# A change to a kernel

A Trainium2 kernel in raw Bass. Each change is traced through the code before it is run; then its result is given, and at the end why.

## The inputs

From the reference program:

~~~python
D_MODEL = 1024
BATCH = 1
SEQ = 256
DEPTH = 1
N_HEADS_DIL = 6
N_HEADS_MOBA = 6
N_HEADS_MEM = 4
N_HEADS_MIX = N_HEADS_DIL + N_HEADS_MOBA + N_HEADS_MEM
HEAD_DIM = D_MODEL // N_HEADS_MIX
W_DIL = N_HEADS_DIL * HEAD_DIM
W_MOBA = N_HEADS_MOBA * HEAD_DIM
W_MEM = N_HEADS_MEM * HEAD_DIM
MIX_WIDTH = W_DIL + W_MOBA + W_MEM
IN_WIDTH = 3 * W_DIL + 3 * W_MOBA + W_MEM
DIL_CONFIGS = ((128, 1), (512, 4), (2048, 16))
BAND_BLOCK = 128
MOBA_BLOCK = 256
MOBA_TOPK = 3
MOBA_QBLOCK = 128
MEM_LEN = 256
PEER_HEADS = 8
PEER_NKEYS = 128
PEER_EXPERTS = PEER_NKEYS * PEER_NKEYS
PEER_TOPK = 16
PEER_DKEY = 256
PEER_CHUNK = 128
RMS_EPS = 1e-6
NEG_INF = -1e30
DEPTH_2 = 2
CHUNK = 64
Q_BLOCK = 128
EPS = 1e-6
HEAD_DIM_2 = 64
FOX_HEADS = 8
FOX_W = FOX_HEADS * HEAD_DIM_2
SB_HEADS = 8
SB_W = SB_HEADS * HEAD_DIM_2
MLA_HEADS = 8
MLA_Q_RANK = 384
MLA_KV_RANK = 256
MLA_NOPE = 64
MLA_ROPE = 32
MLA_V = 64
MLA_W = MLA_HEADS * MLA_V
ROPE_BASE = 10000.0
N_BRANCH = 3
def setup_inputs(seed=0):
    out = dict(first_inputs(seed))
    for name, value in second_inputs(seed + 1).items():
        if name != "x":
            out[name + "_2"] = value
    return out
def setup_inputs(seed=0):
    import zlib
    import numpy as np
    out = dict(_drawn_inputs(seed))
    spreads = {}
    factors = {'qg_dil': 4.753,
     'kg_dil': 4.646,
     'qg_moba': 3.911,
     'kg_moba': 4.167,
     'qg_mem': 4.331,
     'kg_mem': 3.908,
     'g_memtok': 3.229,
     'og_dil': 3.725,
     'og_moba': 3.534,
     'og_mem': 4.26,
     'g_ffn': 2.944,
     'g_mix_2': 2.832,
     'b_ada_2': 5.403,
     'g_mla_q_2': 8.0,
     'w_mla_uq_2': 2.874,
     'g_mla_kv_2': 8.0}
    for name, (base, spread) in spreads.items():
        noise = np.random.default_rng([zlib.crc32(name.encode()), seed]).standard_normal(out[name].shape)
        drawn = base * np.exp(spread * noise) if base else spread * noise
        out[name] = jnp.asarray(drawn.astype(out[name].dtype))
    for name, factor in factors.items():
        out[name] = (out[name] * factor).astype(out[name].dtype)
    return out
~~~

## The kernel

This version passes the check below. Parts that the changes do not touch are left out, as marked.

~~~python
import math
from contextlib import ExitStack
import numpy as np
import concourse.bass as bass
from concourse import mybir
F32 = mybir.dt.float32
F32R = mybir.dt.float32r
U32 = mybir.dt.uint32
I32 = mybir.dt.int32
ALU = mybir.AluOpType
ACT = mybir.ActivationFunctionType
AX_X = mybir.AxisListType.X
P = 128
D = 1024
DC = D // P
S = 256
# ... lines 17 to 30 left out
AHEAD = 48
# ... lines 32 to 41 left out
L_QL, L_KVL, L_F, L_KR, L_FQK, L_FV, L_SQK, L_SV, L_UQ, L_UK, L_UV, L_GATE, L_WO, L_OUT, L_FFN, L_SLOTS = (
# ... lines 43 to 67 left out
UNITS = [(r // 2, 2 * k + r % 2) for k in range(4) for r in range(6)]
NUNIT = len(UNITS)
def nth_soft(u):
    return sum(br != BREAK for br, _ in UNITS[:u])
def nth_break(u):
    return sum(br == BREAK for br, _ in UNITS[:u])
# ... lines 74 to 129 left out
def build(nc, stream, consts, early, vecs, x_in, mem_in, keys_in, pos_in, cond_in, sel_in, ada_in, out):
    with ExitStack() as ctx:
        def sb(name, shape, dt=F32):
            return ctx.enter_context(nc.sbuf_tensor(name, shape, dt))
        def sem(name):
            return ctx.enter_context(nc.semaphore(name))
# ... lines 136 to 157 left out
        root, rstd = roots[:, 0, :], roots[:, 1, :]
        act2 = sb("act2", [P, 2, S])
        wgt2 = sb("wgt2", [P, 2, S])
# ... lines 161 to 163 left out
        class Cut:
            def __init__(self):
                self.at = 0
            def __call__(self, *shape):
                n = int(np.prod(shape))
# ... lines 169 to 192 left out
        cut.at = AHEAD * S
# ... lines 194 to 197 left out
        cut.at = qry_at
# ... lines 199 to 202 left out
        cut.at = query_end
# ... lines 204 to 216 left out
        G = arena[:, :].rearrange("p (i t) -> p i t", i=NKEY)
# ... lines 218 to 223 left out
        cut.at = shared_end
# ... lines 225 to 231 left out
        prod = cut(1, S)
# ... lines 233 to 245 left out
        merged = lq
        lk_first = cond[:, :].rearrange("p (a b) -> p a b", a=4)
        lk_last = nc.alloc_sbuf_tensor_at("latent_keys", [P, 4, S], F32, offset=w_at)
        ones = cut(S)
        def lk(h, rows):
            return lk_first[rows, h, :] if h < 4 else lk_last[rows, h - 4, :]
# ... lines 252 to 305 left out
        max_ready = sem("max_ready")
        exp_done = sem("exp_done")
        prob_ready = sem("prob_ready")
        pt_full = sem("probsT_full")
        pt_copied = sem("probsT_copied")
        pv_full = sem("pv_full")
        out_taken = sem("head_pair_taken")
        mix_full = sem("mix_full")
        mix_taken = sem("mix_taken")
        cand_exp = sem("cand_shifted")
        gate_exp = sem("gate_exp_done")
        picks_ready = sem("picks_ready")
        hot_ready = sem("row_one_hots_ready")
        col_ready = sem("first_column_one_hots_ready")
        col_last = sem("last_column_one_hots_ready")
        turn_full = sem("picks_turned")
        turn_out = sem("picks_evicted")
        pg_scaled = sem("pick_grid_scaled")
        pg_full = sem("pick_grid_full")
        pg_out = sem("pick_grid_evicted")
        ada_loaded = [sem(f"ada_late{i}_loaded") for i in range(6)]
        half_begun = sem("half_slot_begun")
        hi_ready = sem("high_parts_ready")
        lo_ready = sem("low_parts_ready")
        usplit_ready = sem("normed_parts_ready")
        ada_used = sem("ada_used")
        ada_early_loaded = [sem(f"ada_early{i}_loaded") for i in range(8)]
        ada_early_used = sem("ada_early_used")
        rows_set = sem("forget_rows_of_ones_set")
        cum_moved = sem("forget_sums_moved")
        mod_ready = sem("mod_ready")
        acc_zero = sem("acc_zero")
        a_full = sem("expert_act_full")
        gelu_done = sem("gelu_done")
        w_ready = sem("expert_weight_ready")
        y_step = sem("expert_sum_step")
        y_taken = sem("sums_taken")
        turn_ready = sem("angles_ready")
        rope_ready = sem("rope_tables_ready")
        f_ready = sem("forget_logs_ready")
        cum_ready = sem("cum_ready")
        cq_ready = sem("latents_normed")
        rot_ready = sem("rotated_ready")
        gate_ready = sem("gates_ready")
        x_chunk = sem("residual_chunk_ready")
        sq_chunk = sem("squared_chunk_ready")
        wide_sum = sem("wide_square_sum_ready")
        wide_root = sem("wide_root_ready")
        u_chunk = sem("normed_chunk_ready")
        uhi_chunk = sem("normed_high_chunk_ready")
        ulo_chunk = sem("normed_low_chunk_ready")
        latent_sq = sem("latent_squares_ready")
        latent_sum = sem("latent_sums_ready")
        latent_root = sem("latent_root_ready")
        mhi_chunk = sem("merged_high_chunk_ready")
        mlo_chunk = sem("merged_low_chunk_ready")
        act_zero = sem("ffn_zero_ready")
        abs_ready = sem("abs_z_ready")
        ln_ready = sem("sb_logs_ready")
        sp_ready = sem("softplus_ready")
        c_full = sem("suffix_full")
# ... lines 367 to 372 stand in the diff
        up_full = sem("ffn_up_full")
        h_ready = sem("ffn_hidden_ready")
        d_step = sem("ffn_down_step")
        fin_ready = sem("final_ready")
        stored = sem("stored")
        block = ctx.enter_context(nc.Block())
        heads1 = ([(h // 2, 3 + h // 2, h, False, v_dil, h) for h in range(6)]
                  + [(12 + h // 2, 14 + h // 2, None, True, v_mem, h) for h in range(4)]
                  + [(6 + h // 2, 9 + h // 2, 6 + h, False, v_moba, h) for h in range(6)])
        def layer_col(n):
            return V_LAYER + n
        @block.sync
        def _(sp):
            for k in range(4):
                sp.dma_start(xT[:, 2 * k:2 * k + 2, :], x_in[:, 2 * k:2 * k + 2, :]).then_inc(x_loaded[k], 16)
            for s in range(2):
                sp.dma_start(ring[:, s, :], stream[s]).then_inc(loaded[s], 16)
            sp.dma_start(memT, mem_in).then_inc(mem_loaded, 16)
            for s in range(2, RING):
                sp.dma_start(ring[:, s, :], stream[s]).then_inc(loaded[s], 16)
            sp.dma_start(erl, early).then_inc(early_loaded, 16)
            sp.dma_start(cst[:, 512:C_KEEP], consts[:, 512:C_KEEP]).then_inc(cst_loaded, 16)
            sp.dma_start(cond[:, :], cond_in).then_inc(cond_loaded, 16)
            sp.dma_start(pos_i[:, :], pos_in).then_inc(pos_loaded, 16)
            nfirst = (S_PEER // RING) - 1
            for n in range(RING, 5 * RING):
                sp.wait_ge(slot_begun, n + 2 - RING)
                row = FIRST_ROWS[n] if n < S_OUT1 else n
                sp.dma_start(ring[:, n % RING, :], stream[row]).then_inc(loaded[n % RING], 16)
            with sp.Fori(5, 1 + nfirst) as it:
                for s in range(RING):
                    sp.wait_ge(slot_begun, it * RING + (s + 2 - RING))
                    sp.dma_start(ring[:, s, :], stream[it * RING + s]).then_inc(loaded[s], 16)
            sp.wait_ge(mix_taken, M_OUT1)
            sp.dma_start(keysT, keys_in).then_inc(keys_loaded, 16)
            def refill(it, s, row):
                sp.wait_ge(slot_begun, it * RING + (s + 2 - RING))
                sp.dma_start(ring[:, s, :], stream[row]).then_inc(loaded[s], 16)
            def row_of(n):
                if n < S_PEER or n > S_PEER + 2 * AHEAD:
                    return n
                if n < S_PEER + AHEAD:
                    return S_PEER + max(0, 2 * (n - S_PEER) - 1)
                if n < S_PEER + 2 * AHEAD:
                    return S_PEER + 2 * (n - S_PEER - AHEAD + 1)
                return S_PEER + 2 * AHEAD - 1
            first, turned, last = S_PEER // RING, (S_PEER + AHEAD) // RING, (S_PEER + 2 * AHEAD) // RING
            for s in range(RING):
                refill(first, s, row_of(first * RING + s))
            with sp.Fori(first + 1, turned) as it:
                for s in range(RING):
                    refill(it, s, it * (2 * RING) + (2 * s - S_PEER - 1))
            for s in range(RING):
                refill(turned, s, row_of(turned * RING + s))
            with sp.Fori(turned + 1, last) as it:
                for s in range(RING):
                    refill(it, s, it * (2 * RING) + (2 * s + 2 - S_PEER - 2 * AHEAD))
            for s in range(RING):
                refill(last, s, row_of(last * RING + s))
            with sp.Fori(last + 1, S_LAYER // RING) as it:
                for s in range(RING):
# ... lines 434 to 444 left out
        def _(pe):
# ... lines 446 to 619 left out
            def zero_sums():
                pe.wait_ge(acc_zero, 1)
                for b in range(4):
                    pe.matmul(bank[4 + b][:, :], act2[:, 0, 0:P], cst[:, C_IDENT:C_IDENT + 512],
# ... lines 624 to 698 left out
            with pe.Fori(0, NLAYER) as l:
# ... lines 700 to 744 left out
                for j in range(8):
                    project(L_FQK + j, LT_FQK + j)
# ... lines 747 to 779 left out
                def unit_scores(u):
                    br, h = UNITS[u]
# ... lines 782 to 784 left out
                    if br == BREAK:
# ... lines 786 to 789 left out
                    if br == LATENT and h == 0:
                        pe.wait_ge(rot_ready, l + 1)
                    for qt, keys, col in ((0, P, 0), (1, S, P)):
                        rows = slice(qt * P, (qt + 1) * P)
                        if br == FOX:
# ... lines 795 to 799 left out
                def unit_turn(u):
# ... lines 801 to 803 left out
                    elif UNITS[u - 2][0] == BREAK:
# ... lines 805 to 820 left out
                def unit_values(u):
                    br, h = UNITS[u]
                    if br == BREAK:
# ... lines 824 to 826 left out
                    else:
                        a = nth_soft(u)
                        pe.wait_ge(pt_copied, soft0 + (HEADS1 + a + 1))
                        v, pt, done = f_v if br == FOX else m_v, pt_sb[:, a % 2, :], pv_full
# ... lines 831 to 846 left out
                def branch_out(jj):
                    pe.wait_ge(mix_taken, mixed + (M_OUT1 + jj - 1))
                    y = jj // 8 * 4
                    passes(LH_WO + jj, before,
                           lambda c: (bank[4 + jj % 2][:, 0:S], c % 4 == 0, c % 4 == 3),
                           lambda c: y_hi[:, y + c % 4, :], lambda c: y_lo[:, y + c % 4, :]).then_inc(mix_full, 1)
                pe.wait_ge(out_taken, l * (NUNIT // 2) + (8 + NUNIT // 2))
                for jj in range(24):
                    branch_out(jj)
# ... lines 856 to 888 left out
                for b in range(4):
                    pe.matmul(bank[4 + b][:, :], wgt2[:, 1, 0:P], cst[:, C_IDENT:C_IDENT + 512],
# ... lines 891 to 903 left out
        def _(act):
            def evict(t, dst, more=0, func=ACT.Copy, scale=1.0, bias=0.0, width=S, rows=P, cols=None):
                act.wait_ge(tile_full, more + (t + 1))
                src = bank[t % 2][0:rows, 0:width]
                return act.activation(dst, src, func, scale=scale, bias=bias).then_inc(tile_out, 1)
            def square(dst, src, scale=D ** -0.5):
                return act.activation(dst, src, ACT.Square, scale=scale)
            def root_of(dst, src, scale=1.0):
                return act.activation(dst, src, ACT.Sqrt, scale=scale, bias=small[:, 0:1])
# ... lines 913 to 921 left out
            root_of(root[:, 0:S], bank[2][:, 0:S]).then_inc(x_root, 1)
# ... lines 923 to 931 left out
            def pair_root(p):
# ... lines 933 to 935 left out
                act.activation(root[:, :], bank[6 + p % 2][:, :], ACT.Sqrt, scale=1.0 / HD,
                               bias=small[:, 0:1]).then_inc(proot_ready, 1)
            for j in range(W_IN_QK + MEM_K):
                evict(T_QK + j, qk[:, j, :])
                if j == 1:
                    act.wait_ge(mem_sum, 1)
                    root_of(wgt2[:, 0, :], bank[2][:, 0:S]).then_inc(mem_root, 1)
# ... lines 943 to 969 left out
            for a in range(16 + 2):
# ... lines 971 to 984 left out
                if a == 16:
                    act.wait_ge(og_sum, 2)
                    root_of(root[:, 0:S], bank[5][:, 0:S], 1.0 / 384).then_inc(og_root, 1)
                    root_of(root[:, S:2 * S], bank[5][:, S:2 * S], 1.0 / 256).then_inc(og_root, 1)
# ... lines 989 to 991 left out
            root_of(wgt2[:, 0, :], bank[4][:, 0:S], 1.0 / 384).then_inc(og_root, 1)
# ... lines 993 to 996 left out
            root_of(root[:, 0:S], bank[0][:, 0:S]).then_inc(p_root, 1)
# ... lines 998 to 1007 left out
            def gelu(i, more, dst=None):
# ... lines 1009 to 1011 left out
                act.activation(act2[:, i % 2, :] if dst is None else dst, bank[i % 2][:, 0:S], ACT.Gelu)\
# ... lines 1013 to 1107 left out
            def square_root(dst, src, scale):
                return act.activation(dst, src, ACT.Sqrt, scale=scale, bias=small[:, 0:1])
            def take_wide_root(w):
                act.wait_ge(wide_sum, w)
                square_root(root[:, 0:S], bank[2][:, 0:S], 1.0).then_inc(wide_root, 1)
# ... lines 1113 to 1115 left out
            with act.Fori(0, NLAYER) as l:
                tiles = l * L_TILES
                def ev(t, dst, **kw):
                    return evict(T_LAYER + t, dst, tiles, **kw)
# ... lines 1120 to 1131 left out
                def ev_heads(t, dst, scale=1.0):
                    act.wait_ge(tile_full, tiles + (T_LAYER + t + 1))
                    for i in range(2):
                        m = act.activation(dst[i], bank[t % 2][i * HD:(i + 1) * HD, 0:S], ACT.Copy, scale=scale)
                    m.then_inc(tile_out, 1)
                def evict_slot(k):
                    if k < L_KVL:
                        ev(LT_QL + k, qlT[:, k, :])
                    elif k < L_F:
                        ev(LT_KVL + k - L_KVL, kvlT[:, k - L_KVL, :])
                    elif k == L_F:
                        ev(LT_F, fb[0:8, 0, :], rows=8, func=ACT.Identity, bias=small[0:8, 1:2])
                    elif k < L_FQK:
                        ev(LT_KR + k - L_KR, kr_raw[:, k - L_KR, :])
                    elif k < L_FV:
                        dst, h = (fq, 2 * (k - L_FQK)) if k - L_FQK < 4 else (fk, 2 * (k - L_FQK - 4))
                        ev_heads(LT_FQK + k - L_FQK, [dst[0:HD, h + i, :] for i in range(2)],
                                 SCALE if k - L_FQK < 4 else 1.0)
                    elif k == L_SQK - 1:
                        for tt in range(2):
                            ev(LT_FV + tt, f_v[:, tt, :], width=512)
                    elif L_SQK <= k < L_SV:
                        ev(LT_SQK + k - L_SQK, sqk[:, k - L_SQK, :], scale=SCALE if k - L_SQK < 4 else 1.0)
                    elif k == L_UQ - 1:
                        for tt in range(2):
                            ev(LT_SV + tt, s_v[:, tt, :], width=512)
                for k in range(1, L_UQ + 1):
# ... lines 1159 to 1163 left out
                    if k == L_FQK:
                        act.wait_ge(latent_sum, l + 1)
                        square_root(root[:, 0:S], bank[2][:, 0:S], 1.0 / 384)
                        square_root(root[:, S:2 * S], bank[2][:, S:2 * S], 1.0 / 256).then_inc(latent_root, 1)
                        act.preload_act_table_set("natural_log_exp_and_others")
                    if k == L_FQK + 9:
                        act.wait_ge(cum_ready, l + 1)
                        act.dma_start(fk[HD:HD + 1, :, :], ncum[0:8, 1, :]).then_inc(cum_moved, 16)
                    if k == L_FQK + 4:
# ... lines 1173 to 1179 left out
                for j in range(2):
                    ev(LT_UQ + 4 + j, act2[:, j, :], scale=MLA_SCALE)
                for j in range(2):
                    ev(LT_UQ + 6 + j, wgt2[:, j, :], scale=MLA_SCALE)
# ... lines 1184 to 1236 left out
                for br in range(3):
                    g = gates[:, 8 * br:8 * br + 8, :].rearrange("p a b -> p (a b)")
                    act.activation(g, g, ACT.Sigmoid).then_inc(gate_ready, 1)
                    for h in (2 * br + 3, 2 * br + 4):
                        weight_high(LH_WO + h)
                act.preload_act_table(ACT.Sqrt)
                def merged_high(c):
                    act.wait_ge(merged_ready, l * DC + (c + 1))
                    act.activation(m_hi[:, c, :], merged[:, c, :], ACT.Copy).then_inc(mhi_chunk, 1)
# ... lines 1246 to 1248 left out
                        merged_high(h - 19)
                for c in (5, 6, 7):
                    if c < 7:
                        weight_high(LH_OUT + c - 5)
                    merged_high(c)
                for j in range(8):
                    weight_high(LH_OUT + 2 * j + 2)
                    if j:
                        square_chunk(j - 1, wide + DC)
                    if j < 7:
                        weight_high(LH_OUT + 2 * j + 3)
                weight_high(LH_FFN + 1)
                square_chunk(DC - 1, wide + DC)
                take_wide_root(l * L_WIDE + 2)
                act.preload_act_table(ACT.Silu)
                weight_high(LH_FFN + 2)
                for c in range(DC):
                    high_chunk(c, wide + DC, vec[:, 24 + c:25 + c])
                weight_high(LH_FFN + 3)
                def silu(f, more):
                    act.wait_ge(g_full, more + (f + 1))
                    if f >= 2:
                        act.wait_ge(h_ready, more + (f - 1))
                    act.activation(act2[:, f % 2, :], bank[2 * (f % 2)][:, 0:S], ACT.Silu).then_inc(silu_done, 1)
                before = l * L_HALVES + (PEER_HALVES + LH_FFN)
                def ffn_high(k, it=0):
                    split_slot(S_LAYER + L_FFN + k, k, uses + it, before + it * 12)
                for k in range(2, 5):
                    ffn_high(k)
                    if k in (2, 4):
                        silu(k // 2 - 1, l * FT)
                with act.Fori(0, (FT - 2) // 2) as it:
                    for r in (2, 3):
                        for k in range(3 * r - 1, 3 * r + 2):
                            ffn_high(k, it)
                        silu(r, l * FT + it * 2)
                ffn_high(3 * FT - 1)
            act.preload_act_table(ACT.Sqrt)
            for c in range(DC):
                square_chunk(c, NLAYER * L_WIDE * DC)
            take_wide_root(NLAYER * L_WIDE + 1)
        @block.gpsimd
        def _(pool):
            def low_half(n, h, before):
                pool.wait_ge(hi_ready, before + (h + 1))
                pool.tensor_tensor(part_lo[:, h % 4, :], ring[:, n % RING, (h % 2) * 512:(h % 2 + 1) * 512],
                                   part_hi[:, h % 4, :], ALU.subtract).then_inc(lo_ready, 1)
            with pool.Fori(0, AHEAD // 6) as it:
                for r in range(6):
                    for h in (2 * r, 2 * r + 1):
                        low_half(S_PEER + r, h, it * 12)
            def column_hots(q, it):
                pool.wait_ge(pg_full, it * 4 + (q + 1))
                for t in (0, 1):
                    at = it * 16 + q * 4 + t
                    m = pool.tensor_scalar(hot_j[:, q, t, :], cst[:, C_IOTA:C_IOTA + P], pickT[:, 1, at:at + 1], None,
                                           ALU.is_equal)
                m.then_inc(col_ready, 1)
            pool.wait_ge(turn_out, 1)
            for it in range(S // 16):
                for q in range(4):
                    column_hots(q, it)
# ... lines 1311 to 1316 stand in the diff
                return v.scalar_tensor_tensor(dst, src, gain, r, ALU.mult, ALU.mult).then_inc(done, 1)
            v.memset(small[:, :], EPS)
            v.drain().then_inc(bias_ready, 1)
            v.wait_ge(vec_loaded, 16)
            for lo, n in ((0, 3), (6, 3), (12, 2)):
                g = vec[:, V_GQK + lo:V_GQK + lo + n]
                v.tensor_scalar(g, g, SCALE, None, ALU.mult)
            for k in range(4):
                v.wait_ge(x_loaded[k], 16)
            v.wait_ge(x_root, 1)
            v.reciprocal(rstd[:, 0:S], root[:, 0:S])
            v.drain()
            for c in range(DC):
                normed(uT[:, c, :], xT[:, c, :], vec[:, V_GMIX + c:V_GMIX + c + 1], rstd[:, 0:S], x_normed)
            v.wait_ge(early_loaded, 16)
            v.wait_ge(cst_loaded, 16)
            for p in range(9):
                if p < 8:
                    v.wait_ge(tile_out, T_QK + 2 * p + 2)
                    pair = qk[:, 2 * p:2 * p + 2, :].rearrange("p a b -> p (a b)")
                    v.tensor_tensor(pairsq[:, p, :], pair, pair, ALU.mult).then_inc(psq_ready, 1)
                if p == 0:
                    v.wait_ge(mem_root, 1)
                    v.reciprocal(wgt2[:, 1, :], wgt2[:, 0, :])
                    v.drain()
                    for c in range(DC):
                        m = v.scalar_tensor_tensor(memT[:, c, :], memT[:, c, :], vec[:, V_GMEM + c:V_GMEM + c + 1],
                                                   wgt2[:, 1, :], ALU.mult, ALU.mult)
                    m.then_inc(mem_normed, 1)
                if p < 6:
                    v.scalar_tensor_tensor(bias[:, p, :], erl[:, E_DIST:E_DIST + 384], DIL_SLOPES[p],
                                           erl[:, E_LOGM:E_LOGM + 384], ALU.mult, ALU.add)
                    v.scalar_tensor_tensor(bias[:, 6 + p, :], erl[:, E_DIST:E_DIST + 384], MOBA_SLOPES[p],
                                           cst[:, C_CAUS:C_CAUS + 384], ALU.mult, ALU.add)
                if p >= 1:
                    v.wait_ge(proot_ready, p)
                    v.reciprocal(rstd[:, :], root[:, :]).then_inc(pnorm_ready, 1)
                    v.drain()
                    for j in range(2):
                        t = 2 * (p - 1) + j
                        v.scalar_tensor_tensor(qk[:, t, :], qk[:, t, :], vec[:, V_GQK + t:V_GQK + t + 1],
                                               rstd[:, j * S:(j + 1) * S], ALU.mult, ALU.mult)
                    v.drain()
            v.drain().then_inc(pnorm_ready, 1)
            def modulation_early(n):
                if n < 8:
                    v.wait_ge(cond_ready, 1)
                v.wait_ge(ada_early_loaded[n % 8], 16 * (n // 8 + 1))
                w = ada_early[:, n % 8, :]
                v.tensor_tensor_reduce(w, w, cond[:, :], 1.0, 0.0, ALU.mult, ALU.add,
                                       mod[:, 0, n:n + 1]).then_inc(ada_early_used, 1)
            def top(a):
                v.wait_ge(score_full, a + 1)
                if a >= 3:
                    v.wait_ge(exp_done, a - 2)
                v.memset(small[:, 63:64], 0.0)
                _, _, at, full, _, _ = heads1[a]
                mx = small[:, 24 + 2 * (a % 3):26 + 2 * (a % 3)]
                b = bank[2 + a % 2]
                if full:
                    v.tensor_copy(sc_sb[:, a % 3, :], b[:, :])
                    m = v.tensor_reduce(mx, b[:, :].rearrange("p (q k) -> p q k", q=2), AX_X, ALU.max)
                else:
                    for qt, lo, hi in ((0, 0, P), (1, P, 384)):
                        m = v.tensor_tensor_reduce(sc_sb[:, a % 3, lo:hi], b[:, lo:hi], bias[:, at, lo:hi],
                                                   1.0, LOWEST, ALU.add, ALU.max, mx[:, qt:qt + 1])
# ... lines 1383 to 1386 left out
            def normalise(a):
                v.wait_ge(exp_done, a + 1)
                r = small[:, 32 + 2 * (a % 3):34 + 2 * (a % 3)]
                v.reciprocal(r, small[:, 16 + 2 * (a % 3):18 + 2 * (a % 3)])
# ... lines 1391 to 1413 left out
            for g, (r, src, pairs) in enumerate(((rstd[:, 0:S], root[:, 0:S], (0, 1, 2)),
                                                 (rstd[:, S:2 * S], root[:, S:2 * S], (3, 4)),
                                                 (wgt2[:, 1, :], wgt2[:, 0, :], (5, 6, 7)))):
                v.wait_ge(og_root, g + 1)
                v.reciprocal(r, src)
                v.drain()
                group_normed(r, pairs)
            for j in range(M_OUT1):
                v.wait_ge(mix_full, j + 1)
                v.tensor_tensor(xT[:, j, :], bank[j][:, 0:S], xT[:, j, :], ALU.add).then_inc(mix_taken, 1)
            v.wait_ge(p_root, 1)
            v.reciprocal(rstd[:, 0:S], root[:, 0:S])
            v.drain()
            for c in range(DC):
                normed(uT[:, c, :], xT[:, c, :], vec[:, V_GFFN + c:V_GFFN + c + 1], rstd[:, 0:S], p_normed)
            v.memset(act2[:, 0, 0:P], 0.0).then_inc(acc_zero, 1)
# ... lines 1430 to 1438 left out
            for k in range(2):
                r = tab[:, k, :]
                v.tensor_scalar(kf, ang, 1.0 / (2 * math.pi), 0.25 if k == 0 else 0.0, ALU.mult, ALU.add)
                v.drain()
                v.tensor_scalar(kf, kf, MAGIC, None, ALU.add)
# ... lines 1444 to 1446 left out
                v.scalar_tensor_tensor(r, kf, -6.28125, ang, ALU.mult, ALU.add)
                v.drain()
                v.scalar_tensor_tensor(r, kf, -0.0019340515136718750, r, ALU.mult, ALU.add)
                v.drain()
                v.scalar_tensor_tensor(r, kf, -(2 * math.pi - 6.28125 - 0.0019340515136718750), r, ALU.mult, ALU.add)
                v.drain()
                if k == 0:
                    v.tensor_scalar(r, r, math.pi / 2, None, ALU.add)
# ... lines 1455 to 1481 left out
            for tt in range(2):
# ... lines 1483 to 1487 left out
                v.tensor_tensor(cnd,
                                topv[:, tt, 0:8, :].unsqueeze(3).to_broadcast([P, 8, 16, 16]),
                                topv[:, tt, 8:16, :].unsqueeze(2).to_broadcast([P, 8, 16, 16]), ALU.add)
# ... lines 1491 to 1507 left out
                for side in range(2):
# ... lines 1509 to 1515 left out
                    v.tensor_reduce(picks[:, side, tt, :], eq3, AX_X, ALU.add)
# ... lines 1517 to 1519 left out
            v.tensor_reduce(gsum.rearrange("p a b -> p (a b)"), bests.rearrange("p a b c -> p (a b) c"), AX_X, ALU.add)
            v.drain()
            v.reciprocal(gsum, gsum)
# ... lines 1523 to 1533 left out
            def scale_grid(q, it):
                v.wait_ge(pg_full, it * 4 + (q + 5))
                part = G[:, 0:AHEAD, bass.ds(it * 16 + q * 4, 4)]
                v.tensor_tensor(part, bank[q][:, :].rearrange("p (t i) -> p i t", t=4)[:, 0:AHEAD, :], part,
# ... lines 1538 to 1561 left out
            def weigh(i, more, gi):
                v.wait_ge(gelu_done, more + (i + 2))
                v.wait_ge(y_step, more + (i - 1))
                v.tensor_tensor(wgt2[:, i % 2, :], act2[:, i % 2, :], gi, ALU.mult)
                v.drain()
                split_weights(wgt2[:, i % 2, :], i)
# ... lines 1568 to 1571 left out
            def modulation(r, it):
                v.wait_ge(ada_loaded[r], it * 16 + 16)
                w = ada_late[:, r, :]
                v.tensor_tensor_reduce(w, w, cond[:, :], 1.0, 0.0, ALU.mult, ALU.add,
# ... lines 1576 to 1601 left out
                    weigh(AHEAD + r + 2, it * 6, G[:, bass.ds(it * 6 + AHEAD + r + 2, 1), :].rearrange("p a b -> p (a b)"))
                keep_modulation(it * 6 + ADA_EARLY)
            with v.Fori(turns, (NKEY - AHEAD - 2) // 6) as it:
                for r in range(6):
                    low_parts(k0 + 2 * r + 4, it)
                    low_parts(k0 + 2 * r + 5, it)
                    weigh(AHEAD + r + 2, it * 6, G[:, bass.ds(it * 6 + AHEAD + r + 2, 1), :].rearrange("p a b -> p (a b)"))
            for l in range(NLAYER):
                vl = V_LAYER + l * VL_COLS
                v.tensor_tensor(mod[:, l, :], mod[:, l, :], vec[:, vl + VL_BADA:vl + VL_BADA + ADA], ALU.add)
                v.drain()
                for k, (col, gv) in enumerate(((8, VL_GMIX), (32, VL_GFFN))):
                    v.scalar_tensor_tensor(gmod[:, l, 8 * k:8 * k + 8], mod[:, l, col:col + 8], 1.0,
                                           vec[:, vl + gv:vl + gv + 8], ALU.add, ALU.mult)
            v.wait_ge(y_step, NKEY)
            for c in range(DC):
                v.tensor_tensor(xT[:, c, :], bank[4 + c // 2][:, (c % 2) * S:(c % 2 + 1) * S], xT[:, c, :],
                                ALU.add).then_inc(x_chunk, 1)
            def normed_chunks(w, at, gain, shift):
                v.wait_ge(wide_root, w)
                v.reciprocal(rstd[:, 0:S], root[:, 0:S])
                v.drain()
                for c in range(DC + 1):
                    if c < DC:
                        v.scalar_tensor_tensor(uT[:, c, :], xT[:, c, :], gain(c), rstd[:, 0:S], ALU.mult, ALU.mult)\
                            .then_inc(u_chunk, 1)
                    if c:
                        v.wait_ge(uhi_chunk, at + c)
                        v.scalar_tensor_tensor(u_lo[:, c - 1, :], uT[:, c - 1, :], shift(c - 1), u_hi[:, c - 1, :],
                                               ALU.add, ALU.subtract).then_inc(ulo_chunk, 1)
            with v.Fori(0, NLAYER) as l:
                def lv(n, w=1):
                    return vec[:, bass.ds(l * VL_COLS + (V_LAYER + n), w)]
                def flat(a):
                    return a.rearrange("p a b -> p (a b)")
                def modc(n):
                    return flat(mod[:, bass.ds(l, 1), n:n + 1])
                gm = small[:, 40:56]
                v.memset(ones, 1.0)
                v.tensor_copy(gm, flat(gmod[:, bass.ds(l, 1), :]))
                v.tensor_copy(small[:, 1:2], lv(VL_BF))
                v.tensor_copy(small[:, 2:7], lv(VL_GQ, 5))
                v.tensor_copy(vec[:, 0:ADA], flat(mod[:, bass.ds(l, 1), :]))
                v.drain()
                before, wide = l * L_HALVES + PEER_HALVES, l * (L_WIDE * DC)
                def weight_low(h):
                    v.wait_ge(hi_ready, before + (h + 1))
                    w = half_width(h)
                    v.tensor_tensor(part_lo[:, h % 4, 0:w], ring[:, slot_of_half(h) % RING, (h % 2) * w:(h % 2 + 1) * w],
                                    part_hi[:, h % 4, 0:w], ALU.subtract).then_inc(lo_ready, 1)
                for h in range(3):
                    weight_low(h)
                normed_chunks(l * L_WIDE + 1, wide, lambda c: gm[:, c:c + 1], lambda c: vec[:, c:c + 1])
                weight_low(3)
                for k in range(1, L_UQ):
                    if k < L_UQ - 1:
                        weight_low(2 * k + 2)
                        weight_low(2 * k + 3)
                    if k == L_F + 1:
                        v.wait_ge(tile_out, l * L_TILES + T_LAYER + LT_KVL + 2)
                        v.tensor_tensor(sq_latent[:, 0:3, :], qlT, qlT, ALU.mult)
# ... lines 1663 to 1673 stand in the diff
                        m.then_inc(cq_ready, 1)
                    if k == L_FQK + 3:
                        v.wait_ge(rope_ready, 1)
# ... lines 1677 to 1684 stand in the diff
                    if k == L_FQK + 6:
                        v.wait_ge(f_ready, l + 1)
                        v.scalar_tensor_tensor(fb[0:8, 4, :], fb[0:8, 0, :], 0.0, fb[0:8, 3, :], ALU.min, ALU.subtract)
                        v.drain()
                        v.tensor_tensor_scan(ncum[0:8, 0, :], ones[0:8, :],
                                             fb[0:8, 4, :], 0.0, ALU.mult, ALU.add)
                        v.drain()
                        v.tensor_scalar(ncum[0:8, 1, :], ncum[0:8, 0, :], -1.0, None, ALU.mult).then_inc(cum_ready, 1)
                v.wait_ge(tile_out, l * L_TILES + T_LAYER + LT_UQ + 8)
                for k in range(2):
                    v.tensor_tensor(act2[:, k, :], act2[:, k, :], cosT[:, :], ALU.mult)
                    v.tensor_tensor(wgt2[:, k, :], wgt2[:, k, :], sinT[:, :], ALU.mult)
                v.drain()
                for h in range(8):
                    rows = slice(h % 4 * 32, (h % 4 + 1) * 32)
                    m = v.tensor_tensor(lq[HD:HD + 32, h, :], act2[rows, h // 4, :], wgt2[rows, h // 4, :], ALU.add)
                m.then_inc(rot_ready, 1)
                v.drain()
                v.memset(wgt2[:, 1, 0:P], 0.0).then_inc(act_zero, 1)
                soft0, break0, unit0 = l * HEADS2, l * SBH, l * NUNIT
                def unit_top(u):
                    v.wait_ge(score_full, unit0 + (HEADS1 + u + 1))
                    br, h = UNITS[u]
                    o = bank[2 + u % 2]
                    if br == BREAK:
                        b = nth_break(u)
                        if b >= 3:
                            v.wait_ge(sbpv_full, break0 + (b - 2))
                        z = z_sb[:, b % 3, :]
                        v.tensor_copy(z, o[:, 0:384]).then_inc(score_read, 1)
                        v.drain()
                        v.scalar_tensor_tensor(e_sb[:, b % 3, :], z, -1.0, z, ALU.mult, ALU.max).then_inc(abs_ready, 1)
                        return
                    a = nth_soft(u)
                    v.wait_ge(exp_done, soft0 + (HEADS1 + max(0, a - 2)))
                    v.memset(small[:, 63:64], 0.0)
                    mx = small[:, 24 + 2 * (a % 3):26 + 2 * (a % 3)]
                    mask = C_CAUS if br == FOX else C_CHNK
                    for qt, lo, hi in ((0, 0, P), (1, P, 384)):
                        m = v.tensor_tensor_reduce(sc_sb[:, a % 3, lo:hi], o[:, lo:hi], cst[:, mask + lo:mask + hi],
                                                   1.0, LOWEST, ALU.add, ALU.max, mx[:, qt:qt + 1])
                    m.then_inc(score_read, 1)
                    v.drain()
                    v.tensor_scalar(small[:, 8 + 2 * (a % 3):10 + 2 * (a % 3)], mx, -1.0, None, ALU.mult)\
                        .then_inc(max_ready, 1)
                def unit_mid(u):
                    if UNITS[u][0] == BREAK:
                        b = nth_break(u)
                        v.wait_ge(ln_ready, break0 + (b + 1))
                        z, s_ = z_sb[:, b % 3, :], sp_sb[:, b % 3, :]
                        if b >= 3:
                            v.wait_ge(c_full, break0 + (b - 2))
                        v.scalar_tensor_tensor(s_, z, 0.0, e_sb[:, b % 3, :], ALU.max, ALU.add)
                        v.drain()
                        v.tensor_tensor(s_, s_, cst[:, C_SB01:C_SB01 + 384], ALU.mult)
                        v.tensor_tensor(z, z, cst[:, C_SBNEG:C_SBNEG + 384], ALU.add)
                        v.drain().then_inc(sp_ready, 1)
                        return
                    a = nth_soft(u)
                    v.wait_ge(exp_done, soft0 + (HEADS1 + a + 1))
                    r = small[:, 32 + 2 * (a % 3):34 + 2 * (a % 3)]
                    v.reciprocal(r, small[:, 16 + 2 * (a % 3):18 + 2 * (a % 3)])
                    v.drain()
                    for qt, lo, hi in ((0, 0, P), (1, P, 384)):
                        pr = pr_sb[:, a % 3, lo:hi]
                        m = v.tensor_scalar(pr, pr, r[:, qt:qt + 1], None, ALU.mult)
                    m.then_inc(prob_ready, 1)
                def unit_exponent(u):
                    if UNITS[u][0] != BREAK:
                        return
                    b = nth_break(u)
                    v.wait_ge(c_full, break0 + (b + 1))
                    z = z_sb[:, b % 3, :]
                    v.tensor_tensor(z, z, bank[4 + u % 2][:, 0:384], ALU.subtract).then_inc(ex_ready, 1)
                def take_pair(u):
                    br, h = UNITS[u]
                    if br == BREAK:
                        v.wait_ge(sbpv_full, break0 + (nth_break(u) + 1))
                    else:
                        v.wait_ge(pv_full, soft0 + (HEADS1 + nth_soft(u) + 1))
                    at = {FOX: 0, LATENT: 4, BREAK: 8}[br] + h // 2
                    o = bank[6 + (u // 2) % 2][:, 0:S]
                    v.tensor_copy(y_hi[:, at, :], o)
                    v.drain()
                    v.tensor_tensor(y_lo[:, at, :], o, y_hi[:, at, :], ALU.subtract).then_inc(out_taken, 1)
                weight_low(LH_GATE)
                weight_low(LH_GATE + 1)
                for s in range(NUNIT + 5):
                    if 0 <= s - 3 < NUNIT:
                        unit_exponent(s - 3)
                    for u in (s - 5, s - 4):
                        if 0 <= u < NUNIT and u % 2 and u + steps_to_values(u) + 1 == s:
                            take_pair(u)
                    if s < NUNIT:
                        unit_top(s)
                    if s < NUNIT:
                        weight_low(LH_GATE + 2 * s + 2)
                    if 0 <= s - 1 < NUNIT:
                        unit_mid(s - 1)
                    if s + 1 < NUNIT:
                        weight_low(LH_GATE + 2 * s + 3)
                mixed = l * L_MIX
                def merged_low(c):
                    v.wait_ge(mhi_chunk, l * DC + (c + 1))
                    v.tensor_tensor(m_lo[:, c, :], merged[:, c, :], m_hi[:, c, :], ALU.subtract)\
                        .then_inc(mlo_chunk, 1)
                weight_low(LH_WO + 1)
                for jj in range(24):
                    br, j = jj // 8, jj % 8
                    weight_low(LH_WO + jj + 2)
                    if br == 2 and j >= 2:
                        merged_low(j - 2)
# ... lines 1797 to 1810 stand in the diff
                    v.wait_ge(mix_full, mixed + (M_OUT1 + 24 + j + 1))
                    v.scalar_tensor_tensor(xT[:, j, :], bank[4 + j % 2][:, 0:S], vec[:, 16 + j:17 + j], xT[:, j, :],
                                           ALU.mult, ALU.add).then_inc(mix_taken, 1)
                    v.drain().then_inc(x_chunk, 1)
                for j in range(8):
                    weight_low(LH_OUT + 2 * j + 2)
                    if j:
                        add_out(j - 1)
                    if j < 7:
                        weight_low(LH_OUT + 2 * j + 3)
                add_out(7)
                weight_low(LH_FFN + 1)
                normed_chunks(l * L_WIDE + 2, wide + DC, lambda c: gm[:, 8 + c:9 + c], lambda c: vec[:, 24 + c:25 + c])
                for h in (2, 3):
                    weight_low(LH_FFN + h)
                def hidden(f, more):
                    v.wait_ge(up_full, more + (f + 1))
                    v.wait_ge(silu_done, more + (f + 1))
                    if f >= 2:
                        v.wait_ge(d_step, more + (f - 1))
                    v.tensor_tensor(wgt2[:, f % 2, :], bank[1 + 2 * (f % 2)][:, 0:S], act2[:, f % 2, :], ALU.mult)
                    v.drain()
                    v.tensor_copy(w_hi[:, f % 2, :], wgt2[:, f % 2, :])
                    v.drain()
                    v.tensor_tensor(w_lo[:, f % 2, :], wgt2[:, f % 2, :], w_hi[:, f % 2, :], ALU.subtract)\
                        .then_inc(h_ready, 1)
                def ffn_low(k, it=0):
                    rest_of_slot(S_LAYER + L_FFN + k, k, l * L_HALVES + (PEER_HALVES + LH_FFN) + it * 12)
                for k in range(2, 6):
                    ffn_low(k)
                    if k in (3, 5):
                        hidden(k // 2 - 1, l * FT)
                with v.Fori(0, (FT - 2) // 2) as it:
                    for r in (2, 3):
                        for k in range(3 * r, 3 * r + 3):
                            ffn_low(k, it)
                        hidden(r, l * FT + it * 2)
                v.wait_ge(d_step, l * FT + FT)
                for c in range(DC):
                    v.scalar_tensor_tensor(xT[:, c, :], bank[4 + c // 2][:, (c % 2) * S:(c % 2 + 1) * S],
                                           vec[:, 40 + c:41 + c], xT[:, c, :], ALU.mult, ALU.add).then_inc(x_chunk, 1)
                v.drain()
            v.wait_ge(wide_root, NLAYER * L_WIDE + 1)
            v.reciprocal(rstd[:, 0:S], root[:, 0:S])
            v.drain()
            for c in range(DC):
                v.scalar_tensor_tensor(uT[:, c, :], xT[:, c, :], vec[:, V_GFIN + c:V_GFIN + c + 1], rstd[:, 0:S],
                                       ALU.mult, ALU.mult).then_inc(fin_ready, 1)
def feature_tile(w):
    k, m = w.shape
    return w.reshape(k // P, P, m).transpose(1, 0, 2).reshape(P, -1)
def weight_stream(i):
    out = np.zeros((NSLOT, P, 1024), np.float32)
    at = [0]
    def put(block):
        out[at[0], :, :block.shape[1]] = block
        at[0] += 1
    def tiles(w, per=1):
        for j in range(0, w.shape[1], P * per):
            put(np.concatenate([feature_tile(w[:, j + t * P:j + (t + 1) * P]) for t in range(per)], axis=1))
    def chunks(w, per):
        for c in range(0, w.shape[0], P * per):
# ... lines 1873 to 1934 left out
    at = V_GQK
# ... lines 1936 to 1943 left out
        at = V_LAYER + l * VL_COLS
# ... lines 1945 to 1979 left out
~~~

## The check

Each version is built for the chip and then run in the instruction-level simulator with its race detector on. The run must end, and the outputs must be finite and agree with the reference within bounds. A version can fail by a data race, a semaphore race, a deadlock, NaN or inf, wrong values, a read of memory that it has not written, or a refusal by the build. The simulator fills memory that was never written with NaN and refuses most reads of bytes that still belong to an earlier tile. The race detector takes semaphore waits and drains, with what follows from them, as order. Queue order serves between TensorE's matmuls and transposes, except in the row-tile case below; on another engine it does not order a compute instruction's write after an earlier compute instruction's read, whatever the distance. It also counts as data races, when nothing orders them, two engines on one PSUM bank and 32-partition quadrant, reads included; two matmuls from different row tiles of one tiling mode into one bank and quadrant; and two Pool instructions in which different Q7 cores both read or both write the same 16 partitions, the cores being counted from each operand's start partition. A wait on an engine's compute instruction covers its earlier compute instructions. Most reads of SBUF or PSUM bytes last written under another tensor's name are refused, padding included.

## Change 1, to the kernel above

~~~diff
--- before.py
+++ after.py
@@ -367,6 +367,8 @@
         ex_ready = sem("sb_exponent_ready")
         a_ready = sem("sb_weights_ready")
         sbpv_full = sem("sb_pv_full")
+        branch_gated = sem("branch_gated")
+        branch_added = sem("branch_added")
         merged_ready = sem("merged_ready")
         g_full = sem("ffn_gate_full")
         silu_done = sem("silu_done")
@@ -1311,6 +1313,10 @@
             for l in range(NLAYER):
                 pool.wait_ge(x_chunk, l * (L_WIDE * DC) + 1)
                 pool.memset(fq[HD:HD + 1, :, :], 1.0).then_inc(rows_set, 1)
+                for jj in range(8, 24):
+                    pool.wait_ge(branch_gated, l * 16 + (jj - 7))
+                    m = pool.tensor_tensor(merged[:, jj % 8, :], merged[:, jj % 8, :], wgt2[:, jj % 2, :], ALU.add)
+                    m.then_inc(branch_added if jj < 16 else merged_ready, 1)
         @block.vector
         def _(v):
             def normed(dst, src, gain, r, done):
@@ -1663,11 +1669,16 @@
                         v.tensor_tensor(sq_kv, kvlT, kvlT, ALU.mult).then_inc(latent_sq, 1)
                     if k == L_FQK + 1:
                         v.wait_ge(latent_root, l + 1)
-                        v.reciprocal(rstd[:, :], root[:, :])
+                        v.reciprocal(rstd[:, 0:S], root[:, 0:S])
+                    if k == L_FQK + 2:
                         v.drain()
                         for c in range(3):
                             v.scalar_tensor_tensor(qlT[:, c, :], qlT[:, c, :], small[:, 2 + c:3 + c], rstd[:, 0:S],
                                                    ALU.mult, ALU.mult)
+                    if k == L_FQK + 7:
+                        v.reciprocal(rstd[:, S:2 * S], root[:, S:2 * S])
+                    if k == L_FQK + 8:
+                        v.drain()
                         for c in range(2):
                             m = v.scalar_tensor_tensor(kvlT[:, c, :], kvlT[:, c, :], small[:, 5 + c:6 + c],
                                                        rstd[:, S:2 * S], ALU.mult, ALU.mult)
@@ -1677,8 +1688,9 @@
                         v.wait_ge(tile_out, l * L_TILES + T_LAYER + LT_KR + 2)
                         v.tensor_tensor(kr_raw[:, 0, :], kr_raw[:, 0, :], cosT[:, :], ALU.mult)
                         v.tensor_tensor(kr_raw[:, 1, :], kr_raw[:, 1, :], sinT[:, :], ALU.mult)
-                        v.drain()
-                        for part in (lk_first, lk_last):
+                    for at, part in ((L_FQK + 4, lk_first), (L_FQK + 5, lk_last)):
+                        if k == at:
+                            v.drain()
                             v.tensor_tensor(part[HD:HD + 32, :, :],
                                             kr_raw[HD:HD + 32, 0, :].unsqueeze(1).to_broadcast([32, 4, S]),
                                             kr_raw[HD:HD + 32, 1, :].unsqueeze(1).to_broadcast([32, 4, S]), ALU.add)
@@ -1797,14 +1809,14 @@
                     v.wait_ge(mix_full, mixed + (M_OUT1 + jj + 1))
                     if j == 0:
                         v.wait_ge(gate_ready, l * 3 + (br + 1))
-                    dst = merged[:, j, :] if br == 0 else prod[:, 0, :]
+                    if jj >= 18:
+                        v.wait_ge(merged_ready, l * DC + (jj - 17))
+                    elif jj >= 10:
+                        v.wait_ge(branch_added, l * DC + (jj - 9))
+                    dst = merged[:, j, :] if br == 0 else wgt2[:, jj % 2, :]
                     v.tensor_tensor(dst, bank[4 + jj % 2][:, 0:S], gates[:, jj, :], ALU.mult).then_inc(mix_taken, 1)
                     if br:
-                        v.drain()
-                        m = v.tensor_tensor(merged[:, j, :], merged[:, j, :], prod[:, 0, :], ALU.add)
-                        if br == 2:
-                            m.then_inc(merged_ready, 1)
-                        v.drain()
+                        v.drain().then_inc(branch_gated, 1)
                 merged_low(DC - 2)
                 merged_low(DC - 1)
                 def add_out(j):
~~~

### Trace

1. Hunks in order.
- Hunk 1 adds the semaphores `branch_gated` and `branch_added`.
- Hunk 2 gives Pool, per layer, sixteen adds `merged[:, jj % 8, :] += wgt2[:, jj % 2, :]`, which increment `branch_added` (jj 8 to 15) or `merged_ready` (jj 16 to 23).
- Hunk 3 splits the latent reciprocal: `rstd[:, 0:S]` at k = L_FQK+1 with its use at +2, and `rstd[:, S:2S]` at +7 with its use and `cq_ready` at +8.
- Hunk 4 moves the two rotary key adds into `lk_first` and `lk_last` to +4 and +5, with a drain before each.
- Hunk 5 makes Vector write the gated product to `wgt2[:, jj % 2, :]` in place of `prod`, adds waits, and drops Vector's own add.

2. Hunk 1: the counts. Vector increments `branch_gated` once for each jj from 8 to 23, 16 per layer. Pool waits `l * 16 + (jj - 7)`: 1 at jj=8, 9 at jj=16, 16 at jj=23; in the next layer 17 at jj=8. `branch_added` rises 8 per layer, and Vector's waits are `l * DC + (jj - 9)`: 1 at jj=10, 8 at jj=17. `merged_ready` rises 8 per layer as before, and its waits run from 1 at jj=18 to 6 at jj=23. Each semaphore has one incrementing engine, so the counts agree with their waits.

3. Hunk 2: does Pool read its operands after they are written? The increment is `v.drain().then_inc(branch_gated, 1)`, after the write of `wgt2`. It also follows Vector's br==0 writes of `merged`. At jj=8, therefore, both operands are complete. Both are fp32 tensors in SBUF starting at partition 0, legal on GpSimd, and each core serves the same partitions in each add.

4. Does Pool's second pass over `merged` see its first pass complete? At jj=16 Pool reads `merged[:, 0, :]`, written by its jj=8 add. The Trainium skill's GPSIMD page says Pool instructions do not form a barrier between cores. Here Vector waits `branch_added` at 7 before its jj=16 write, which covers adds 8 to 14, and Pool then waits `branch_gated` at 9. At jj=17 the wait is 8, covering adds 8 to 15. For jj=18 onward the order carries through the same Vector stream. The chain is complete.

5. Does Vector overwrite a half of `wgt2` that Pool still reads? jj=8 and jj=9 use halves 0 and 1. jj=10 waits `branch_added` at 1, so add 8 has read half 0. jj=17 waits 8, so add 15 is done. jj=18 waits `merged_ready` at 1, so add 16 is done. jj=23 waits 6, so add 21 is done. The alternation is safe in the middle and at the switch of semaphore.

6. Can the new waits form a cycle? At jj=18 Vector runs `merged_low(0)`, which waits `mhi_chunk`. ACT's `merged_high(0)` waits `merged_ready` at 1, from Pool's add 16, which needs `branch_gated` at 9, issued at jj=16. All of it lies earlier. Pool's `memset` of the `fq` row waits `x_chunk` at the start of the layer, and its next wait comes in the same layer. The printed code gives no cycle.

7. Hunk 3: is `root[:, S:2 * S]` still the latent root at L_FQK+7? ACT writes both halves under `latent_root`, and the wait at +1 covers both. The printed ACT writes of `root` after that go to `root[:, 0:S]` by `take_wide_root`, late in the layer. The reciprocal at +1 is followed by a drain at +2 before the use; the one at +7 by a drain at +8. `cq_ready` now comes at +8, which is L_FQK+8, eight slots on and before the L_SQK and L_UQ slots; the Vector loop reaches it because it runs to L_UQ. The PE line that waits `cq_ready` is left out, but the latents feed the L_UQ projections.

8. Hunk 4: the products in `kr_raw` are written at +3 and drained at +4 before the first add. The second add at +5 follows another drain. The later `m.then_inc(rot_ready, 1)` and its surroundings come after both adds on Vector. This hunk moves work without losing an order.

9. Hunk 5: who else depends on the bytes of `wgt2`? Before the attention units Vector runs `v.memset(wgt2[:, 1, 0:P], 0.0).then_inc(act_zero, 1)`. The PE stream, after `for jj in range(24): branch_out(jj)`, has `pe.matmul(bank[4 + b][:, :], wgt2[:, 1, 0:P], cst[:, C_IDENT:C_IDENT + 512],` for b in 0 to 3. That matmul is there to zero banks 4 to 7 with a zero stationary operand before the FFN's down sums accumulate. Its remaining arguments are left out.

10. Are those bytes still zero when it runs? Before the change Vector wrote the product to `prod`, and none of its printed code between the memset and `hidden` wrote `wgt2`. After the change jj=9, 11, ..., 23 each write `wgt2[:, 1, :]`, all 256 columns, so columns 0 to 127 included. No printed line clears half 1 again. The `act_zero` count was reached long before, so it does not make the PE see zeros.

11. Could the PE run this matmul before jj=9, so that zeros are still read? It is queued after all 24 `branch_out` calls. `branch_out(23)` waits `mix_taken` at `mixed + (M_OUT1 + 22)`, which covers Vector's jj=0 to 21, and `mix_taken` is incremented by the very write into `wgt2`. The Trainium skill's TensorE page says matmuls start and complete in program order, with only LDWEIGHTS pulled ahead. The banks also force the place: the output projection reads `bank[4 + j % 2]` in `add_out`, so banks 4 and 5 can be zeroed only after it. At the latest jj=23 product the bytes are gated branch values, and the last `m_lo` writes, later on Vector, are needed by the projection.

12. Is it a race rather than a wrong value? The output projection needs `m_lo` from `merged_low(7)`, which Vector issues after jj=23 and signals by `mlo_chunk`; a wait on it covers the earlier Vector writes. The PE's waits in that part are left out, but the projection cannot be right without them. The read is thus ordered after the write, and sees finite data.

13. What does the nonzero operand do? The matmul computes `lhsT.T @ rhs`. With identity in the first 128 columns of rhs, columns 0 to 127 of each bank receive the transpose of the product for jj=23; the other columns receive its product with other constants. The down projection then accumulates onto this, and the closing code reads `bank[4 + c // 2]`, scales by `vec[:, 40 + c:41 + c]` and adds it to `xT`. The error has the size of a gated branch output, and enters the residual of every layer.

14. Ranking. Order, counts and cycles in the added handshake hold. The fault that is certain on every schedule is the lost zero in `wgt2[:, 1, 0:P]`, which seeds the FFN sums with gated products. The values stay finite unless the constants beyond the identity are very large, which the printed lines do not show. The forecast is a failure by wrong values.

Verdict before the run: it gives wrong values (chance of passing: 5 in 100).

### Result

The version produced NaN or inf.

~~~text
NonfiniteError: dt.float32@xT_set+256:[[2048, 128], [1, 256]]_acted has 16129 nonfinite elements, 49.2218017578125%
~~~

## Trying a fix

Steps 9 to 13 found this fault. `xT_set+256` is chunk 1, fed by bank 4's columns 256 to 511, beyond the identity that step 13 separates. The 16129 nonfinite elements are 127 × 127, likely from mask constants multiplied by step 10's leftover product. The zeros need restoring after Pool's last read.

~~~diff
--- before.py
+++ after.py
@@ -1819,4 +1819,6 @@
                         v.drain().then_inc(branch_gated, 1)
                 merged_low(DC - 2)
+                v.wait_ge(merged_ready, l * DC + DC)
+                v.memset(wgt2[:, 1, 0:P], 0.0)
                 merged_low(DC - 1)
                 def add_out(j):
~~~

`merged_ready` at `l * DC + DC` orders the new memset after Pool's add 23, the last reader of half 1. The last `mlo_chunk` increment follows the memset on Vector, so the output projection's wait should carry its order to the PE. Keeping the early memset leaves the `act_zero` count alone. The wait itself needs only `branch_gated` increments already issued, so it adds no cycle. The remaining risk is a second fault in left-out lines that the NaN hid. Chance of passing: 86 in 100.

The patched version passed the check.

The pass confirms that refilling `wgt2[:, 1, 0:P]` after Pool's add 23 removes the fault; the patched version was not run on a chip. The patch cures it and keeps the whole handover to Pool, but the early memset's zeros now serve nothing. Calling add 23 "the last reader of half 1" is false: the PE and `hidden` read it later. That the projection's wait orders the memset guesses at left-out lines.

## Why change 1 failed

The rule comes from the code: `wgt2[:, 1, 0:P]` must hold zeros when the PE runs `pe.matmul(bank[4 + b][:, :], wgt2[:, 1, 0:P], cst[:, C_IDENT:C_IDENT + 512],`. Before the change the product went to `prod`, so the zeros survived.

If the masks are near `NEG_INF = -1e30`, likely ACT's Square of `xT` overflows, not the matmul. A chip would be harmed too: the code's own arithmetic uses a nonzero seed.

The trace in hindsight. Steps 9 to 12 reached the cause; step 13 went wrong on its size. It said "The error has the size of a gated branch output", which weighed only the 128 identity columns and left the other 384 as "other constants".

The printed code warned about them: `cst` also holds the additive masks `C_CAUS` and `C_CHNK`, each read 384 wide, and `C_SBNEG`, and the reference has `NEG_INF = -1e30`. The sums go into `xT`, and ACT squares `xT` chunk by chunk. A value of 1e30 squared exceeds fp32. Step 14 named very large constants as the exception and then ranked wrong values first. The order of the constants is not printed, so this made NaN or inf likely, not certain.

The counts in steps 2 to 6 stand on recount, and the patched version passed with them unchanged. The trace named no second fault, and the runs showed none.

To carry over. When a change reuses a scratch buffer, look for a later reader that relies on values set there earlier, such as zeros. When the lost zeros multiply a table, ask whether the table holds mask constants and whether a square follows.
